# A change to a kernel

A Trainium2 kernel in Tile. Each change is traced through the code before it is run; then its result is given, and at the end why.

## The inputs

From the reference program:

~~~python
D_MODEL = 1024
BATCH = 1
SEQ = 512
DEPTH = 2
N_MIXERS = 2
RMS_EPS = 1e-6
GM_CHUNK = 128
GM_WIDTH = 2 * D_MODEL
GM_GROUPS = 8
GM_GROUP_DIM = GM_WIDTH // GM_GROUPS
RET_QK_DIM = 256
RET_HEADS = D_MODEL // RET_QK_DIM
RET_V_DIM = 2 * D_MODEL // RET_HEADS
RET_CHUNK = 128
ROPE_BASE = 10000.0
D_FF = 4 * D_MODEL
N_A = (DEPTH + 1) // 2
N_B = DEPTH // 2
kernel_name = "hybrid_gmlp_retention_trunk"
_drawn_inputs = setup_inputs
def setup_inputs(seed: int = 0) -> dict:
    key = jax.random.key(seed)
    ks = jax.random.split(key, 16)
    f32 = jnp.float32
    nrm = lambda k, shape, scale: jax.random.normal(k, shape, f32) * scale
    return {
        "x": nrm(ks[0], (BATCH, SEQ, D_MODEL), 1.0),
        "norm_mix_g": 1.0 + nrm(ks[1], (DEPTH, D_MODEL), 0.02),
        "norm_ffn_g": 1.0 + nrm(ks[2], (DEPTH, D_MODEL), 0.02),
        "a_w_in": nrm(ks[3], (N_A, D_MODEL, 2 * GM_WIDTH), D_MODEL ** -0.5),
        "a_b_in": nrm(ks[4], (N_A, 2 * GM_WIDTH), 0.02),
        "a_v_norm_g": 1.0 + nrm(ks[5], (N_A, GM_WIDTH), 0.02),
        "a_w_s": nrm(ks[6], (N_A, GM_GROUPS, GM_CHUNK, GM_CHUNK), GM_CHUNK ** -0.5),
        "a_b_s": 1.0 + nrm(ks[7], (N_A, GM_GROUPS, GM_CHUNK), 0.02),
        "a_w_out": nrm(ks[8], (N_A, GM_WIDTH, D_MODEL), GM_WIDTH ** -0.5),
        "b_w_in": nrm(ks[9], (N_B, D_MODEL, 2 * RET_HEADS * (RET_QK_DIM + RET_V_DIM)), D_MODEL ** -0.5),
        "b_head_norm_g": 1.0 + nrm(ks[10], (N_B, RET_HEADS * RET_V_DIM), 0.02),
        "b_w_out": nrm(ks[11], (N_B, RET_HEADS * RET_V_DIM, D_MODEL), (RET_HEADS * RET_V_DIM) ** -0.5),
        "mlp_w1": nrm(ks[12], (DEPTH, D_MODEL, D_FF), D_MODEL ** -0.5),
        "mlp_w2": nrm(ks[13], (DEPTH, D_FF, D_MODEL), D_FF ** -0.5),
        "final_norm_g": 1.0 + nrm(ks[14], (D_MODEL,), 0.02),
    }
def setup_inputs(seed=0):
    import zlib
    import numpy as np
    out = dict(_drawn_inputs(seed))
    spreads = {}
    factors = {'a_b_in': 2.947,
     'a_v_norm_g': 16.573,
     'a_b_s': 18.127,
     'b_head_norm_g': 147.601,
     'final_norm_g': 23.462,
     'norm_ffn_g': 4.578}
    for name, (base, spread) in spreads.items():
        noise = np.random.default_rng([zlib.crc32(name.encode()), seed]).standard_normal(out[name].shape)
        drawn = base * np.exp(spread * noise) if base else spread * noise
        out[name] = __import__('jax').numpy.asarray(drawn.astype(out[name].dtype))
    for name, factor in factors.items():
        out[name] = (out[name] * factor).astype(out[name].dtype)
    return out
~~~

## The kernel

This version passes the check below.

~~~python
from contextlib import ExitStack
import numpy as np
import concourse.bass as bass
import concourse.tile as tile
from concourse import bass_utils, mybir
from concourse.masks import make_identity
from concourse._compat import with_exitstack
F32 = mybir.dt.float32
F32R = mybir.dt.float32r
I32 = mybir.dt.int32
AF = mybir.ActivationFunctionType
ALU = mybir.AluOpType
PSUM = bass.MemoryType.PSUM
P = 128
T = 512
D = 1024
KD = D // P
NT = T // P
FF = 4096
GW = 2048
H = 4
DK = 256
DV = 512
EPS = 1e-6
GELU_C = 0.7978845608028654
GELU_K = 0.044715
class Raw:
    def __init__(self, src, parts=1):
        self.src, self.parts, self.tile, self.done = src, parts, None, 0
class Piece:
    def __init__(self, raw, view, shape):
        self.raw, self.view, self.shape = raw, view, shape
        self.hi = self.lo = None
def pieces_f(w, rows, cols):
    out = []
    for c in range(cols[0], cols[1], 256):
        raw = Raw(w[rows[0] : rows[1], c : c + 256].rearrange("(k p) n -> p k n", p=P))
        for i in range(2):
            out.append(Piece(raw, (slice(None), slice(None), slice(i * P, (i + 1) * P)), [P, 8, P]))
    return out
def pieces_t(w, rows, cols, parts=1):
    out = []
    for r in range(rows[0], rows[1], 512):
        raw = Raw(w[r : r + 512, cols[0] : cols[1]].rearrange("(k p) n -> p k n", p=P), parts)
        for i in range(2):
            out.append(Piece(raw, (slice(None), slice(2 * i, 2 * i + 2), slice(None)), [P, 2, 512]))
    return out
def pieces_o(w, rows, cols):
    out = []
    for c in range(cols[0], cols[1], 512):
        raw = Raw(w[rows[0] : rows[1], c : c + 512].rearrange("(k p) n -> p k n", p=P))
        for i in range(2):
            out.append(Piece(raw, (slice(None), slice(None), slice(i * 256, (i + 1) * 256)), [P, 4, 256]))
    return out
@with_exitstack
def trunk(ctx, tc, x, norm_mix_g, norm_ffn_g, a_w_in, a_b_in, a_v_norm_g, a_w_s, a_b_s, a_w_out,
          b_w_in, b_head_norm_g, b_w_out, mlp_w1, mlp_w2, final_norm_g, trig, decay, out):
    nc = tc.nc
    ctx.enter_context(tc.manual_schedule())
    keep = ctx.enter_context(tc.tile_pool(name="keep", bufs=1))
    wts = ctx.enter_context(tc.tile_pool(name="wts", bufs=3))
    bigp = ctx.enter_context(tc.tile_pool(name="bigp", bufs=10))
    work = ctx.enter_context(tc.tile_pool(name="work", bufs=2))
    psum = ctx.enter_context(tc.tile_pool(name="psum", bufs=6, space=PSUM))
    RAW_BUFS, LOOK = 2, 3
    def big(shape, dt, name):
        return bigp.tile(shape, dt, tag="big", name=name)
    def tmp(name, tag, bufs=2):
        return work.tile([P, T], F32, tag=tag, name=name, bufs=bufs)
    def zt(name):
        return tmp(name, "z", 4)
    def z2t(name):
        return tmp(name, "z2", 4)
    def acc(name):
        return psum.tile([P, 512], F32, tag="acc", name=name, bufs=6)
    def mis(name):
        return psum.tile([P, 512], F32, tag="mis", name=name, bufs=2)
    def f32(ap):
        return ap.bitcast(F32)
    xT = [keep.tile([P, T], F32, name=f"xT{k}") for k in range(KD)]
    hH = [keep.tile([P, T], F32R, name=f"hH{k}") for k in range(KD)]
    hL = [keep.tile([P, T], F32R, name=f"hL{k}") for k in range(KD)]
    ident = keep.tile([P, P], F32, name="ident")
    onesr = keep.tile([P, P], F32R, name="onesr")
    rows = keep.tile([P, P], F32, name="rows")
    gT = keep.tile([P, 80], F32, name="gT")
    wide = keep.tile([P, D], F32, name="wide")
    rbc, r2bc = wide[:, 0:T], wide[:, T:D]
    r4 = keep.tile([P, NT], F32, name="r4")
    rh4 = keep.tile([P, NT], F32, name="rh4")
    vgh = keep.tile([P, 16], F32, name="vgh")
    make_identity(nc, ident)
    nc.gpsimd.memset(rows, 1.0)
    vecs = [
        norm_mix_g.rearrange("l (k p) -> (l k) p", p=P),
        norm_ffn_g.rearrange("l (k p) -> (l k) p", p=P),
        a_v_norm_g.rearrange("l (k p) -> (l k) p", p=P),
        b_head_norm_g.rearrange("l (k p) -> (l k) p", p=P),
        a_b_in[0:1, 0:GW].rearrange("l (k p) -> (l k) p", p=P),
    ]
    rows2 = keep.tile([16, P], F32, name="rows2")
    nc.scalar.dma_start(out=rows2, in_=vecs[0])
    nc.scalar.copy(out=onesr, in_=rows)
    MIX, FFN, VG, HG, BU = 0, 16, 32, 48, 64
    order, steps, raws, pending = [], [], [], []
    pos = {"raw": 0, "piece": 0, "low": 0, "done": 0}
    def load_part(r):
        if r.tile is None:
            r.tile = wts.tile([P] + list(r.src.shape[1:]), F32, tag="raw", name=f"raw{raws.index(r)}", bufs=RAW_BUFS)
        s = r.src.shape[1] // r.parts
        i = r.done
        nc.sync.dma_start(out=r.tile[:, i * s : (i + 1) * s, :], in_=r.src[:, i * s : (i + 1) * s, :])
        r.done += 1
    def load_raws(upto):
        while pos["raw"] < min(upto, len(raws)):
            r = raws[pos["raw"]]
            while r.done < r.parts:
                load_part(r)
            pos["raw"] += 1
    def prep_tiles(i):
        p = order[i]
        p.hi = wts.tile(p.shape, F32R, tag="wH", name=f"wH{i}", bufs=4)
        p.lo = wts.tile(p.shape, F32R, tag="wL", name=f"wL{i}", bufs=3)
    def prep(upto, low=None):
        low = upto if low is None else low
        while pos["piece"] < min(upto, len(order)):
            p = order[pos["piece"]]
            load_raws(raws.index(p.raw) + RAW_BUFS)
            prep_tiles(pos["piece"])
            nc.scalar.copy(out=p.hi, in_=p.raw.tile[p.view])
            pos["piece"] += 1
        while pos["low"] < min(low, len(order)):
            p = order[pos["low"]]
            nc.vector.tensor_sub(out=p.lo, in0=p.raw.tile[p.view], in1=f32(p.hi))
            pos["low"] += 1
    def launch(g):
        if next(g, "end") != "end":
            pending.append(g)
    def advance():
        for g in list(pending):
            if next(g, "end") == "end":
                pending.remove(g)
    def flush():
        while pending:
            advance()
    def refill():
        n = pos["done"]
        prep(n + (LOOK if n >= 4 else 1), n + (LOOK - 1 if n >= 4 else 1))
    def step(fn, *ps):
        for p in ps:
            order.append(p)
            if p.raw not in raws:
                raws.append(p.raw)
        steps.append((fn, ps))
    def do(fn):
        step(lambda: fn())
    def mm3(ps, ah, al, bh, bl, start, stop):
        nc.tensor.matmul(ps, lhsT=ah, rhs=bh, start=start, stop=False)
        nc.tensor.matmul(ps, lhsT=ah, rhs=bl, start=False, stop=False)
        nc.tensor.matmul(ps, lhsT=al, rhs=bh, start=False, stop=stop)
    state = {}
    def norm_chunk(k, gcol):
        g = gT[:, gcol + k : gcol + k + 1]
        nc.vector.tensor_scalar_mul(hH[k], xT[k], g)
        nc.vector.scalar_tensor_tensor(out=hL[k], in0=xT[k], scalar=g, in1=f32(hH[k]), op0=ALU.mult, op1=ALU.subtract)
        squares(k, gcol)
    def squares(k, gcol):
        if k == 0:
            state["ssq"] = tmp(f"ssq{gcol}", "ssq", 1)
            nc.scalar.activation(state["ssq"], xT[k], AF.Square)
        else:
            sq = tmp(f"sq{gcol}_{k}", "sq")
            nc.scalar.activation(sq, xT[k], AF.Square)
            nc.gpsimd.tensor_tensor(out=state["ssq"], in0=state["ssq"], in1=sq, op=ALU.add)
    def rsqrt(dst, a, n, name):
        y, t = [work.tile([P, n], F32, tag=f"rs{i}_{n}", name=f"{name}_{i}", bufs=2) for i in range(2)]
        nc.vector.tensor_scalar(out=t.bitcast(I32), in0=a.bitcast(I32), scalar1=1, scalar2=None, op0=ALU.logical_shift_right)
        nc.vector.tensor_scalar(out=y.bitcast(I32), in0=t.bitcast(I32), scalar1=-1.0, scalar2=float(0x5F3759DF - (1 << 31)), op0=ALU.mult, op1=ALU.add)
        for i in range(3):
            nc.vector.tensor_mul(t, y, y)
            nc.vector.scalar_tensor_tensor(out=t, in0=t, scalar=0.5, in1=a, op0=ALU.mult, op1=ALU.mult)
            nc.vector.scalar_tensor_tensor(out=dst if i == 2 else y, in0=t, scalar=1.5, in1=y, op0=ALU.subtract, op1=ALU.mult)
    def over_tokens(v):
        return v.unsqueeze(2).broadcast_to([P, NT, P])
    def by_token(v):
        return v.rearrange("p (n j) -> p n j", j=P)
    diag_mask = ident.unsqueeze(1).broadcast_to([P, NT, P])
    def split(src, name):
        tag = "uz" if src.shape[1] == T else "small"
        hi, lo = [work.tile(list(src.shape), F32R, tag=tag, name=f"{name}_{i}", bufs=2) for i in range(2)]
        nc.scalar.copy(out=hi, in_=src)
        nc.vector.tensor_sub(out=lo, in0=src, in1=f32(hi))
        return hi, lo
    def stats(ssq, dst, scale, name):
        hi, lo = split(ssq, f"st_{name}")
        yield
        ps = mis(f"st_{name}")
        nc.tensor.matmul(ps, lhsT=onesr, rhs=hi, start=True, stop=False)
        nc.tensor.matmul(ps, lhsT=onesr, rhs=lo, start=False, stop=True)
        own = tmp(f"own_{name}", "uz")
        a = work.tile([P, NT], F32, tag="ms", name=f"ms_{name}", bufs=2)
        nc.vector.tensor_tensor(out=by_token(own), in0=by_token(ps), in1=diag_mask, op=ALU.mult)
        nc.vector.tensor_reduce(out=a, in_=by_token(own), op=ALU.add, axis=mybir.AxisListType.X)
        nc.vector.tensor_scalar(out=a, in0=a, scalar1=scale, scalar2=EPS, op0=ALU.mult, op1=ALU.add)
        rsqrt(dst, a, NT, f"rs_{name}")
        yield
    def spread(src, dst, name):
        d = []
        for part in split(src, f"sp_{name}"):
            dg = work.tile([P, T], F32R, tag="uz", name=f"dg{len(d)}_{name}", bufs=2)
            nc.vector.tensor_tensor(out=by_token(dg), in0=diag_mask, in1=over_tokens(f32(part)), op=ALU.mult)
            d.append(dg)
        yield
        ps = mis(f"bc_{name}")
        nc.tensor.matmul(ps, lhsT=onesr, rhs=d[0], start=True, stop=False)
        nc.tensor.matmul(ps, lhsT=onesr, rhs=d[1], start=False, stop=True)
        nc.scalar.copy(out=dst, in_=ps)
    def norm(name, wide=True, square=False):
        yield from stats(state["ssq"], r4, 1.0 / D, name)
        if wide:
            yield from spread(r4, rbc, name)
            if square:
                nc.scalar.activation(r2bc, rbc, AF.Square)
    def mm_f(p, ps, bH, bL, ks, last):
        for k in ks:
            mm3(ps, p.hi[:, k, :], p.lo[:, k, :], bH[k], bL[k], k == 0, k == last)
    def mm_o(p, t, ps, bH, bL):
        ts = slice(t * P, (t + 1) * P)
        for k in range(4):
            mm3(ps, p.hi[:, k, ts], p.lo[:, k, ts], bH[:, k, :], bL[:, k, :], k == 0, k == 3)
    def feat(p, bufs, evac, name, behind=None):
        def run(p):
            ps = acc(name)
            mm_f(p, ps, *bufs(), range(8), 7)
            advance()
            refill()
            if behind:
                behind()
            launch(evac(ps))
        step(run, p)
    def feat_late(p, q, evacs, name):
        def run(p, q):
            pa, pb = acc(f"{name}a"), acc(f"{name}b")
            flush()
            for r, ps in ((p, pa), (q, pb)):
                mm_f(r, ps, hH, hL, range(7), 7)
            for r, ps in ((p, pa), (q, pb)):
                mm_f(r, ps, hH, hL, [7], 7)
            advance()
            refill()
            launch(evacs[0](pa))
            launch(evacs[1](pb))
        step(run, p, q)
    def tokens(plist, bufs, evac, name, behind=None, last=None):
        accs = {}
        behind = behind or {}
        def one(i):
            def run(p):
                if i == 0:
                    for n in range(NT):
                        accs[n] = acc(f"{name}_{n}")
                aH, aL = bufs()
                for n in range(NT):
                    s = slice(n * P, (n + 1) * P)
                    for k in range(2):
                        kk = 2 * i + k
                        mm3(accs[n], aH[kk][:, s], aL[kk][:, s], p.hi[:, k, :], p.lo[:, k, :], kk == 0, kk == 7)
                advance()
                refill()
                if i in behind:
                    behind[i]()
                if i == 3:
                    for n in range(NT):
                        launch(evac(n, accs[n]))
            return run
        for i, p in enumerate(plist[:2] if last else plist):
            step(one(i), p)
        if last:
            step(lambda *ps: last(bufs, accs, evac, *ps), *plist[2:])
    def hs():
        return hH, hL
    win = a_w_in[0]
    v_raw, gu, yH, yL, bx = {}, {}, {}, {}, {}
    ssqv = keep.tile([P, NT, 4], F32, name="ssqv")
    rs4 = keep.tile([P, NT], F32, name="rs4")
    xr2 = [big([P, 2, NT, 256], F32, f"xr{b}") for b in range(2)]
    xb = x.rearrange("o (n p) d -> p (o n) d", p=P)
    def load_x(b, h=None):
        s = slice(0, 256) if h is None else slice(h * P, (h + 1) * P)
        nc.sync.dma_start(out=xr2[b // 2][:, b % 2, :, s], in_=xb[:, :, b * 256 + s.start : b * 256 + s.stop])
    def load_a():
        bx["v"] = big([P, GW], F32, "bvb")
        nc.sync.dma_start(out=bx["v"], in_=a_b_in[0, GW : 2 * GW].partition_broadcast(P))
        bx["ws"] = big([P, 2, 8, P], F32, "ws")
        nc.sync.dma_start(out=bx["ws"][:, 0], in_=a_w_s[0].rearrange("g t s -> t g s"))
    def columns(src, lo, hi):
        n = hi - lo
        ps = mis(f"g_t{lo}")
        nc.tensor.transpose(ps[:, 0:n], src[0:n, :], ident[0:n, 0:n])
        nc.vector.tensor_copy(gT[:, lo:hi], ps[:, 0:n])
    def x_chunk(k, first=None):
        ps = mis(f"xt{k}")
        for n in range(NT):
            nc.tensor.transpose(ps[:, n * P : (n + 1) * P], xr2[k // 4][:, k // 2 % 2, n, (k % 2) * P : (k % 2 + 1) * P], ident)
        if first:
            g = gT[:, MIX + k : MIX + k + 1]
            first[0]()
            nc.vector.tensor_scalar_mul(hH[k], ps, g)
            first[1]()
            nc.vector.scalar_tensor_tensor(out=hL[k], in0=ps, scalar=g, in1=f32(hH[k]), op0=ALU.mult, op1=ALU.subtract)
            nc.scalar.copy(out=xT[k], in_=ps)
            squares(k, MIX)
        else:
            nc.scalar.copy(out=xT[k], in_=ps)
            norm_chunk(k, MIX)
    def ws_prep():
        w = bx["ws"]
        for i in range(2):
            ps = mis(f"wst{i}")
            for g in range(4):
                nc.tensor.transpose(ps[:, g * P : (g + 1) * P], w[:, 0, 4 * i + g, :], ident)
            nc.scalar.copy(out=w[:, 1, 4 * i : 4 * i + 4, :], in_=ps.rearrange("p (g t) -> p g t", t=P))
        nc.gpsimd.affine_select(out=w[:, 1], in_=w[:, 1], pattern=[[0, 8], [1, P]], compare_op=ALU.is_ge, fill=0.0, base=0, channel_multiplier=-1)
        bsh = bx["bs"] = w[:, 0]
        nc.sync.dma_start(out=bsh, in_=a_b_s[0].partition_broadcast(P))
        nc.gpsimd.tensor_scalar(out=bsh, in0=bsh, scalar1=0.5, scalar2=None, op0=ALU.mult)
        nc.gpsimd.tensor_scalar(out=vgh, in0=gT[:, VG : VG + 16], scalar1=0.5, scalar2=None, op0=ALU.mult)
    def gelu2(dst, z, z2):
        nc.vector.scalar_tensor_tensor(out=z2, in0=z2, scalar=1.0 / GELU_K, in1=z, op0=ALU.add, op1=ALU.mult)
        nc.scalar.activation(z2, z2, AF.Tanh, scale=GELU_C * GELU_K)
        yield
        nc.vector.scalar_tensor_tensor(out=dst, in0=z2, scalar=1.0, in1=z, op0=ALU.add, op1=ALU.mult)
    def evac_v(j):
        def ev(n, ps):
            if n == 0:
                v_raw[j] = big([P, NT, 512], F32, f"v{j}")
            z, z2 = zt(f"vz{j}_{n}"), z2t(f"vs{j}_{n}")
            nc.vector.scalar_tensor_tensor(out=z, in0=ps, scalar=r4[:, n : n + 1], in1=bx["v"][:, j * 512 : (j + 1) * 512], op0=ALU.mult, op1=ALU.add)
            nc.scalar.activation(z2, z, AF.Square)
            yield
            yield from gelu2(v_raw[j][:, n, :], z, z2)
            nc.scalar.activation(z2, v_raw[j][:, n, :], AF.Square, accum_out=ssqv[:, n, j : j + 1])
        return ev
    def v_stats():
        s = work.tile([P, NT], F32, tag="ms", name="ssv", bufs=2)
        a = work.tile([P, NT], F32, tag="ms2", name="msv", bufs=1)
        nc.vector.tensor_reduce(out=s, in_=ssqv, op=ALU.add, axis=mybir.AxisListType.X)
        nc.vector.tensor_scalar(out=a, in0=s, scalar1=0.25 / GW, scalar2=EPS, op0=ALU.mult, op1=ALU.add)
        rsqrt(rs4, a, NT, "rs_v")
        nc.vector.tensor_scalar_mul(rs4, rs4, 0.5)
        v_scale(0)
    def v_scale(j):
        for n in range(NT):
            v = v_raw[j][:, n, :]
            nc.scalar.activation(v, v, AF.Copy, scale=rs4[:, n : n + 1])
    def evac_u(f):
        def ev(ps):
            j, c = f // 4, f % 4
            if c == 0:
                gu[j] = big([P, 4, T], F32, f"gu{j}")
            z, z2 = zt(f"uz{f}"), z2t(f"us{f}")
            nc.vector.tensor_mul(z, ps, rbc)
            nc.scalar.activation(z, z, AF.Identity, bias=gT[:, BU + f : BU + f + 1])
            nc.scalar.activation(z2, z, AF.Square)
            yield
            yield from gelu2(gu[j][:, c, :], z, z2)
        return ev
    def gate(f):
        j, c, g = f // 4, f % 4, f // 2
        ps = mis(f"sg{f}")
        for n in range(NT):
            nc.tensor.matmul(ps[:, n * P : (n + 1) * P], lhsT=v_raw[j][:, n, c * P : (c + 1) * P], rhs=bx["ws"][:, 1, g, :], start=True, stop=True)
        def gen():
            if c == 0:
                yH[j] = big([P, 4, T], F32R, f"yH{j}")
                yL[j] = big([P, 4, T], F32R, f"yL{j}")
            s = zt(f"sg{f}")
            nc.vector.scalar_tensor_tensor(
                out=s.rearrange("p (n t) -> p n t", t=P),
                in0=ps.rearrange("p (n t) -> p n t", t=P),
                scalar=vgh[:, f : f + 1],
                in1=bx["bs"][:, g : g + 1, :].broadcast_to([P, NT, P]),
                op0=ALU.mult,
                op1=ALU.add,
            )
            nc.gpsimd.tensor_tensor(out=s, in0=s, in1=gu[j][:, c, :], op=ALU.mult)
            yield
            nc.scalar.copy(out=yH[j][:, c, :], in_=s)
            yield
            nc.vector.tensor_sub(out=yL[j][:, c, :], in0=s, in1=f32(yH[j][:, c, :]))
        launch(gen())
    def evac_x(gcol=None, scaled=False):
        def ev(i, ps):
            if scaled:
                t = tmp(f"xs{i}", "uz")
                nc.vector.tensor_mul(t, ps, r2bc)
                nc.vector.tensor_add(xT[i], xT[i], t)
            else:
                nc.vector.tensor_add(xT[i], xT[i], ps)
            if gcol is not None:
                norm_chunk(i, gcol)
        return ev
    def out_piece(p, i, h, name, gcol=None, before=None, behind=None):
        ev = evac_x(gcol)
        def run(p):
            if before:
                before()
            for t in range(2):
                ps = acc(f"{name}{h}_{i}{t}")
                mm_o(p, t, ps, yH[h], yL[h])
                if t == 1:
                    advance()
                    refill()
                    if behind:
                        behind()
                ev(2 * i + t, ps)
        step(run, p)
    def nxt(g, times=1):
        return lambda: [next(g, None) for _ in range(times)]
    nrm = norm("mix0")
    vl = [pieces_t(win, (0, D), (GW + 512 * j, GW + 512 * (j + 1)), parts=4 if j == 0 else 1) for j in range(4)]
    accs0 = {}
    def v0(i):
        def run(p):
            if i == 0:
                for n in range(NT):
                    accs0[n] = acc(f"v0_{n}")
            if i in (1, 2):
                x_chunk(2 * i + 2)
                x_chunk(2 * i + 3)
                prep(i + 2)
            for k in range(2):
                kk = 2 * i + k
                if i == 0 and k == 1:
                    x_chunk(2)
                    x_chunk(3)
                    prep(2)
                if i == 3:
                    prep(5 + k)
                    next(nrm)
                wh, wl = p.hi[:, k, :], p.lo[:, k, :]
                for j, (h, w) in enumerate(((hH, wh), (hH, wl), (hL, wh))):
                    for n in range(NT):
                        nc.tensor.matmul(accs0[n], lhsT=h[kk][:, n * P : (n + 1) * P], rhs=w, start=kk == 0 and j == 0, stop=kk == 7 and j == 2)
                if i == 2 and k == 0:
                    columns(rows, 16, 80)
            if i == 3:
                for n in range(NT):
                    launch(evac_v(0)(n, accs0[n]))
                next(nrm)
        return run
    for i, p in enumerate(vl[0]):
        step(v0(i), p)
    tokens(vl[1], hs, evac_v(1), "v1", {0: nxt(nrm)})
    tokens(vl[2], hs, evac_v(2), "v2", {1: ws_prep})
    tokens(vl[3], hs, evac_v(3), "v3")
    ul = [pieces_f(win, (0, D), (512 * j, 512 * (j + 1))) for j in range(4)]
    ol = [pieces_o(a_w_out[0], (512 * j, 512 * (j + 1)), (0, D)) for j in range(4)]
    def U(j, i, f=None):
        feat(ul[j][i], hs, evac_u(4 * j + i), f"u{j}_{i}", (lambda: gate(f)) if f is not None else None)
    def O(j, i, f=None):
        out_piece(ol[j][i], i, j, "o", FFN if j == 3 else None, behind=(lambda: gate(f)) if f is not None else None)
    do(advance)
    U(0, 0)
    do(v_stats)
    U(0, 1)
    U(0, 2)
    U(0, 3)
    for i in range(4):
        U(1, i, i)
        if i == 1:
            do(lambda: v_scale(1))
    U(2, 0, 4)
    U(2, 1)
    do(lambda: v_scale(2))
    for i in range(4):
        O(0, i)
    U(2, 2, 5)
    U(2, 3, 6)
    U(3, 0, 7)
    U(3, 1)
    do(advance)
    for i in range(4):
        O(1, i, 8 + i)
        if i == 2:
            do(lambda: v_scale(3))
    U(3, 2)
    U(3, 3, 12)
    for i in range(4):
        O(2, i, 13 + i if i < 3 else None)
    do(flush)
    for i in range(4):
        O(3, i)
    aH, aL = {}, {}
    def evac_a(q, i):
        def ev(ps):
            b = 2 * q + i // 4
            if i % 4 == 0:
                aH[b] = big([P, 4, T], F32R, f"aH{q}_{i}")
                aL[b] = big([P, 4, T], F32R, f"aL{q}_{i}")
            h, l = aH[b][:, i % 4, :], aL[b][:, i % 4, :]
            r, s = zt(f"r{i}"), z2t(f"rr{i}")
            nc.scalar.activation(r, ps, AF.Relu)
            nc.scalar.activation(s, r, AF.Square)
            nc.vector.tensor_mul(h, r, r)
            yield
            nc.vector.tensor_sub(out=l, in0=s, in1=f32(h))
        return ev
    def acts(q):
        def get():
            return tuple([d[j][:, c, :] for j in (2 * q, 2 * q + 1) for c in range(4)] for d in (aH, aL))
        return get
    def up(l, q, behind=None, late=False):
        pl = pieces_f(mlp_w1[l], (0, D), (1024 * q, 1024 * (q + 1)))
        behind = behind or {}
        i = 0
        if late:
            feat_late(pl[0], pl[1], (evac_a(q, 0), evac_a(q, 1)), f"up{l}{q}")
            i = 2
        while i < 8:
            feat(pl[i], hs, evac_a(q, i), f"up{l}{q}_{i}", behind.get(i))
            i += 1
    def down(l, q, gcol=None):
        pl = pieces_f(mlp_w2[l], (1024 * q, 1024 * (q + 1)), (0, D))
        ev = evac_x(gcol, True)
        do(flush)
        for i in range(8):
            def evac(ps, i=i):
                ev(i, ps)
                return iter(())
            feat(pl[i], acts(q), evac, f"dn{l}{q}_{i}")
    nrm_f0 = norm("ffn0", square=True)
    up(0, 0, {2: nxt(nrm_f0), 3: nxt(nrm_f0, 2), 5: nxt(nrm_f0)}, late=True)
    up(0, 1)
    down(0, 0)
    up(0, 2)
    down(0, 1)
    up(0, 3)
    down(0, 2)
    down(0, 3, gcol=MIX + 8)
    bw = b_w_in[0]
    QW, KW, VW, GWT = 0, H * DK, 2 * H * DK, 2 * H * DK + H * DV
    nrm1 = norm("mix1")
    tab, qk, vv, pp, oo, gt = {}, {}, {}, {}, {}, {}
    POFF = [0, 512, 896, 1152]
    def load_b():
        tab["t"] = big([P, 4, T], F32, "trg")
        nc.sync.dma_start(out=tab["t"][:, 0:2, :], in_=trig)
        tab["d"] = big([P, H, T], F32, "dec")
        nc.sync.dma_start(out=tab["d"], in_=decay)
    def trig_scaled():
        for i in range(2):
            nc.vector.tensor_mul(tab["t"][:, 2 + i, :], tab["t"][:, i, :], rbc)
    def rope(h, which, pa, pb):
        cos, sin = tab["t"][:, 2, :], tab["t"][:, 3, :]
        if which == 0:
            qk[h] = (big([P, 4, T], F32R, f"qkH{h}"), big([P, 4, T], F32R, f"qkL{h}"))
        m = [zt(f"m{h}{which}{i}") for i in range(4)]
        nc.vector.tensor_mul(m[0], pa, cos)
        nc.vector.tensor_mul(m[3], pa, sin)
        nc.vector.tensor_mul(m[1], pb, sin)
        nc.vector.tensor_mul(m[2], pb, cos)
        nc.gpsimd.tensor_tensor(out=m[0], in0=m[0], in1=m[1], op=ALU.subtract)
        nc.gpsimd.tensor_tensor(out=m[2], in0=m[2], in1=m[3], op=ALU.add)
        yield
        for i, mm in ((0, m[0]), (1, m[2])):
            hi, lo = qk[h][0][:, 2 * which + i, :], qk[h][1][:, 2 * which + i, :]
            nc.scalar.copy(out=hi, in_=mm)
            nc.vector.tensor_sub(out=lo, in0=mm, in1=f32(hi))
    def qk_unit(h, behind=None):
        behind = behind or {}
        for which in range(2):
            c0 = (QW, KW)[which] + h * DK
            pl = pieces_f(bw, (0, D), (c0, c0 + DK))
            got = []
            def evac(ps, which=which, got=got):
                got.append(ps)
                return rope(h, which, *got) if len(got) == 2 else iter(())
            for i in range(2):
                feat(pl[i], hs, evac, f"qk{h}{which}{i}", behind.get(2 * which + i))
    def evac_vv(h):
        def ev(n, ps):
            if n == 0:
                vv[h] = (big([P, NT, DV], F32R, f"vvH{h}"), big([P, NT, DV], F32R, f"vvL{h}"))
            hi, lo = vv[h][0][:, n, :], vv[h][1][:, n, :]
            nc.scalar.activation(hi, ps, AF.Copy, scale=r4[:, n : n + 1])
            nc.vector.scalar_tensor_tensor(out=lo, in0=ps, scalar=r4[:, n : n + 1], in1=f32(hi), op0=ALU.mult, op1=ALU.subtract)
            return iter(())
        return ev
    def scores(h, j):
        if j == 0:
            pp[h] = (big([P, 1280], F32R, f"pH{h}"), big([P, 1280], F32R, f"pL{h}"))
        qh, ql = qk[h]
        n = T - j * P
        ps = mis(f"sc{h}{j}")
        js, iss = slice(j * P, (j + 1) * P), slice(j * P, T)
        for d in range(2):
            mm3(ps[:, :n], qh[:, 2 + d, js], ql[:, 2 + d, js], qh[:, d, iss], ql[:, d, iss], d == 0, d == 1)
        def gen():
            pm = tmp(f"pm{h}{j}", "sq")
            hi, lo = pp[h][0][:, POFF[j] : POFF[j] + n], pp[h][1][:, POFF[j] : POFF[j] + n]
            nc.vector.tensor_mul(pm[:, :n], ps[:, :n], tab["d"][:, h, :n])
            nc.scalar.copy(out=hi, in_=pm[:, :n])
            yield
            nc.vector.tensor_sub(out=lo, in0=pm[:, :n], in1=f32(hi))
        launch(gen())
    def av(h, c):
        if c == 0:
            oo[h] = big([P, 4, T], F32, f"o{h}")
        vhi, vlo = vv[h]
        ph, pl = pp[h]
        ps = mis(f"av{h}{c}")
        cs = slice(c * P, (c + 1) * P)
        for j in range(NT):
            s = slice(POFF[j], POFF[j] + T - j * P)
            mm3(ps[:, j * P :], vhi[:, j, cs], vlo[:, j, cs], ph[:, s], pl[:, s], j == 0, j == NT - 1)
        def gen():
            o = oo[h][:, c, :]
            if c == 0:
                state["ssqh"] = tmp(f"ssqh{h}", "ssq", 1)
                nc.scalar.activation(state["ssqh"], ps, AF.Square)
            else:
                sq = tmp(f"sqh{h}{c}", "sq")
                nc.scalar.activation(sq, ps, AF.Square)
                nc.gpsimd.tensor_tensor(out=state["ssqh"], in0=state["ssqh"], in1=sq, op=ALU.add)
            nc.scalar.activation(o, ps, AF.Copy, scale=gT[:, HG + 4 * h + c : HG + 4 * h + c + 1])
            yield
            yield
            nc.gpsimd.tensor_tensor(out=o, in0=o, in1=gt[h][:, c, :], op=ALU.mult)
        launch(gen())
    def head_norm(h):
        yield from stats(state["ssqh"], rh4, 1.0 / DV, f"h{h}")
        yield from spread(rh4, r2bc, f"h{h}")
    def make_y(h, cs):
        if 0 in cs:
            yH[h] = big([P, 4, T], F32R, f"ryH{h}")
            yL[h] = big([P, 4, T], F32R, f"ryL{h}")
        def gen():
            for c in cs:
                nc.vector.tensor_mul(oo[h][:, c, :], oo[h][:, c, :], r2bc)
                nc.scalar.copy(out=yH[h][:, c, :], in_=oo[h][:, c, :])
            for c in cs:
                nc.vector.tensor_sub(out=yL[h][:, c, :], in0=oo[h][:, c, :], in1=f32(yH[h][:, c, :]))
            return
            yield
        launch(gen())
    def evac_g(h, c):
        def ev(ps):
            if c == 0:
                gt[h] = big([P, 4, T], F32, f"gt{h}")
            z, s = zt(f"gz{h}{c}"), z2t(f"gs{h}{c}")
            nc.vector.tensor_mul(z, ps, rbc)
            nc.scalar.activation(s, z, AF.Sigmoid)
            yield
            nc.gpsimd.tensor_tensor(out=gt[h][:, c, :], in0=z, in1=s, op=ALU.mult)
        return ev
    def v_unit(h, behind=None):
        tokens(pieces_t(bw, (0, D), (VW + h * DV, VW + (h + 1) * DV)), hs, evac_vv(h), f"vv{h}", behind)
    def g_unit(h, behind):
        pl = pieces_f(bw, (0, D), (GWT + h * DV, GWT + (h + 1) * DV))
        for i in range(4):
            feat(pl[i], hs, evac_g(h, i), f"g{h}_{i}", behind.get(i))
    def o_unit(h, gcol=None, behind=None):
        behind = behind or {}
        pl = pieces_o(b_w_out[0], (h * DV, (h + 1) * DV), (0, D))
        for i in range(4):
            out_piece(pl[i], i, h, "ro", gcol, behind=behind.get(i))
    def each(fn, h):
        return {i: (lambda i=i: fn(h, i)) for i in range(4)}
    def finish_head(h):
        g = head_norm(h)
        return {0: nxt(g, 3), 1: nxt(g), 2: lambda: make_y(h, (0, 1)), 3: lambda: make_y(h, (2, 3))}
    v_unit(0, {0: nxt(nrm1), 1: nxt(nrm1, 2), 3: nxt(nrm1)})
    do(trig_scaled)
    qk_unit(0)
    g_unit(0, each(scores, 0))
    qk_unit(1, each(av, 0))
    hn0, sc1 = head_norm(0), each(scores, 1)
    fin = {0: nxt(hn0), 1: nxt(hn0, 2), 2: nxt(hn0), 3: lambda: make_y(0, (0, 1))}
    v_unit(1, {i: (lambda i=i: (sc1[i](), fin[i]())) for i in range(4)})
    av1 = each(av, 1)
    g_unit(1, {0: av1[0], 1: av1[1], 2: lambda: (av1[2](), make_y(0, (2, 3))), 3: av1[3]})
    o_unit(0, behind=finish_head(1))
    for h in (2, 3):
        qk_unit(h)
        v_unit(h, each(scores, h))
        g_unit(h, each(av, h))
        o_unit(h - 1, behind=finish_head(h))
    o_unit(H - 1, gcol=FFN + 8)
    xtok = [None, None]
    r2 = keep.tile([P, NT], F32, name="r2")
    ssf = keep.tile([P, NT, 2], F32, name="ssf")
    ms0 = keep.tile([P, NT], F32, name="ms0")
    def to_tokens(c, n):
        if n == 0:
            xtok[c] = big([P, NT, 512], F32, f"xtok{c}")
        ps = mis(f"tt{c}{n}")
        for k in range(4):
            nc.tensor.transpose(ps[:, k * P : (k + 1) * P], xT[4 * c + k][:, n * P : (n + 1) * P], ident)
        nc.scalar.copy(out=xtok[c][:, n, :], in_=ps)
    nrm_f1 = norm("ffn1", wide=False)
    def s2():
        next(nrm_f1, None)
        nc.vector.tensor_mul(r2, r4, r4)
    def evac_last(q, c):
        def ev(n, ps):
            xv = xtok[c][:, n, :]
            nc.vector.scalar_tensor_tensor(out=xv, in0=ps, scalar=r2[:, n : n + 1], in1=xv, op0=ALU.mult, op1=ALU.add)
            if q == 3:
                nc.scalar.activation(tmp(f"fsq{c}{n}", "sq"), xv, AF.Square, accum_out=ssf[:, n, c : c + 1])
                if c == 0:
                    nc.vector.tensor_scalar(out=ms0[:, n : n + 1], in0=ssf[:, n, 0:1], scalar1=1.0 / D, scalar2=EPS, op0=ALU.mult, op1=ALU.add)
                nc.gpsimd.tensor_tensor(out=xv, in0=xv, in1=wide[:, 512 * c : 512 * (c + 1)], op=ALU.mult)
            return iter(())
        return ev
    def finish(n):
        a = [work.tile([P, 1], F32, tag=f"fa{i}", name=f"fa{i}_{n}", bufs=2) for i in range(3)]
        t, y = [work.tile([P, 1], F32, tag=f"fy{i}", name=f"fy{i}_{n}", bufs=2) for i in range(2)]
        nc.vector.scalar_tensor_tensor(out=a[0], in0=ssf[:, n, 1:2], scalar=1.0 / D, in1=ms0[:, n : n + 1], op0=ALU.mult, op1=ALU.add)
        yield
        nc.vector.tensor_scalar(out=t.bitcast(I32), in0=a[0].bitcast(I32), scalar1=1, scalar2=None, op0=ALU.logical_shift_right)
        nc.vector.tensor_scalar_mul(a[1], a[0], 0.25)
        nc.vector.tensor_scalar_mul(a[2], a[0], 0.0625)
        yield
        nc.vector.tensor_scalar(out=y.bitcast(I32), in0=t.bitcast(I32), scalar1=-1.0, scalar2=float(0x5F3759DF - (1 << 31)), op0=ALU.mult, op1=ALU.add)
        yield
        for i in range(3):
            nc.vector.scalar_tensor_tensor(out=t, in0=y, scalar=a[i], in1=y, op0=ALU.mult, op1=ALU.mult)
            yield
            nc.vector.scalar_tensor_tensor(out=y, in0=t, scalar=3.0, in1=y, op0=ALU.subtract, op1=ALU.mult)
            yield
        o = [zt(f"out{c}{n}") for c in range(2)]
        nc.scalar.activation(o[0], xtok[0][:, n, :], AF.Copy, scale=y)
        nc.sync.dma_start(out=out[0, n * P : (n + 1) * P, 0:512], in_=o[0])
        nc.vector.tensor_scalar_mul(o[1], xtok[1][:, n, :], y)
        nc.sync.dma_start(out=out[0, n * P : (n + 1) * P, 512:1024], in_=o[1])
    def ends(bufs, accs, evac, *ps):
        aH, aL = bufs()
        fins = []
        def go(steps):
            for _ in range(steps):
                for g in list(fins):
                    if next(g, "end") == "end":
                        fins.remove(g)
        for n in range(NT):
            s = slice(n * P, (n + 1) * P)
            for i, p in enumerate(ps):
                for k in range(2):
                    kk = 4 + 2 * i + k
                    mm3(accs[n], aH[kk][:, s], aL[kk][:, s], p.hi[:, k, :], p.lo[:, k, :], False, kk == 7)
            launch(evac(n, accs[n]))
            go(6)
            fins.append(finish(n))
            go(4)
        go(16)
    def down_t(q):
        do(flush)
        for c in range(2):
            tokens(pieces_t(mlp_w2[1], (1024 * q, 1024 * (q + 1)), (512 * c, 512 * (c + 1))), acts(q), evac_last(q, c), f"dt{q}{c}",
                   last=ends if q == 3 and c == 1 else None)
    tt = {2: [(0, 0), (0, 1)], 3: [(0, 2)], 4: [(0, 3)], 5: [(1, 0)], 6: [(1, 1)], 7: [(1, 2), (1, 3)]}
    up(1, 0, {i: (lambda v=v, i=i: ([to_tokens(*a) for a in v], next(nrm_f1) if i == 2 else s2() if i == 3 else None)) for i, v in tt.items()}, late=True)
    def load_gain():
        nc.sync.dma_start(out=wide, in_=final_norm_g.partition_broadcast(P))
        nc.vector.tensor_scalar_mul(wide, wide, 0.125)
    do(load_gain)
    up(1, 1)
    down_t(0)
    up(1, 2)
    down_t(1)
    up(1, 3)
    down_t(2)
    down_t(3)
    for h in range(2):
        load_x(0, h)
        load_part(raws[0])
    load_x(1)
    load_part(raws[0])
    load_part(raws[0])
    load_x(2)
    load_raws(2)
    load_x(3)
    for i in range(1, 5):
        nc.sync.dma_start(out=rows[(i - 1) * 16 : i * 16, :], in_=vecs[i])
    load_a()
    columns(rows2, 0, 16)
    prep_tiles(0)
    for k in range(2):
        p = order[0]
        x_chunk(k, [lambda: nc.scalar.copy(out=p.hi[:, k, :], in_=p.raw.tile[:, k, :]),
                    lambda: nc.vector.tensor_sub(out=p.lo[:, k, :], in0=p.raw.tile[:, k, :], in1=f32(p.hi[:, k, :]))])
    pos["piece"] = pos["low"] = 1
    loaded_b = False
    for fn, ps in steps:
        pos["done"] += len(ps)
        fn(*ps)
        refill()
        if pos["done"] >= 100 and not loaded_b:
            load_b()
            loaded_b = True
    flush()
_INS = ["x", "norm_mix_g", "norm_ffn_g", "a_w_in", "a_b_in", "a_v_norm_g", "a_w_s", "a_b_s", "a_w_out",
        "b_w_in", "b_head_norm_g", "b_w_out", "mlp_w1", "mlp_w2", "final_norm_g"]
_OUTS = [((1, T, D), "float32")]
def _tables():
    f = np.float32
    lin = np.arange(DK // 2, dtype=f) * f(1.0 / (DK // 2 - 1))
    lin[-1] = 1.0
    inv = f(1.0) / np.power(10000.0, lin.astype(np.float64)).astype(f)
    ang = (np.arange(T, dtype=f)[:, None] * inv[None, :]).astype(np.float64)
    trig = np.stack([np.cos(ang).T, np.sin(ang).T], axis=1).astype(f)
    lg = np.log((f(1.0) - f(2.0) ** (f(-5.0) - np.arange(H, dtype=f))).astype(f)).astype(np.float64)
    diff = np.arange(T)[None, :] - np.arange(P)[:, None]
    dec = np.where(diff[None] >= 0, np.exp(lg[:, None, None] * np.maximum(diff, 0)[None]), 0.0)
    dec = (dec * DK**-0.5).astype(f).transpose(1, 0, 2)
    return np.ascontiguousarray(trig), np.ascontiguousarray(dec)
def kernel(**inputs):
    import concourse.bacc as _bacc
    import concourse.tile as _tile
    from concourse.bass_utils import run_bass_kernel_spmd as _run
    nc = _bacc.Bacc("TRN2", target_bir_lowering=False, num_devices=1)
    arrays, args = {}, []
    trig, dec = _tables()
    given = [(n, inputs[n]) for n in _INS] + [("trig", trig), ("decay", dec)]
    for name, a in given:
        a = np.ascontiguousarray(a)
        arrays[f"in_{name}_dram"] = a
        args.append(nc.dram_tensor(f"in_{name}_dram", a.shape, mybir.dt.from_np(a.dtype), kind="ExternalInput").ap())
    for i, (shape, dtype) in enumerate(_OUTS):
        dt = mybir.dt.from_np(np.dtype(dtype))
        args.append(nc.dram_tensor(f"out_{i}_dram", shape, dt, kind="ExternalOutput").ap())
    with _tile.TileContext(nc) as tc:
        trunk(tc, *args)
    r = _run(nc, [arrays], core_ids=[0])
    got = tuple(r.results[0][f"out_{i}_dram"] for i in range(len(_OUTS)))
    return got[0]
~~~

## The check

Each version is built for the chip and then run in the instruction-level simulator with its race detector on. The run must end, and the outputs must be finite and agree with the reference within bounds. A version can fail by a data race, a semaphore race, a deadlock, NaN or inf, wrong values, a read of memory that it has not written, or a refusal by the build. The simulator fills memory that was never written with NaN and refuses most reads of bytes that still belong to an earlier tile. Tile gives a tile its slot at its first write; tiles of one tag take their slots in the order in which the code first writes them, while other ready work may be reordered; a deadlock over slots is found when the kernel is built.

## Change 1, to the kernel above

~~~diff
--- before.py
+++ after.py
@@ -451,7 +451,7 @@
         return run
     for i, p in enumerate(vl[0]):
         step(v0(i), p)
-    tokens(vl[1], hs, evac_v(1), "v1", {0: nxt(nrm)})
+    tokens(vl[1], hs, evac_v(1), "v1", {1: nxt(nrm)})
     tokens(vl[2], hs, evac_v(2), "v2", {1: ws_prep})
     tokens(vl[3], hs, evac_v(3), "v3")
     ul = [pieces_f(win, (0, D), (512 * j, 512 * (j + 1))) for j in range(4)]
@@ -626,7 +626,7 @@
             nc.scalar.activation(o, ps, AF.Copy, scale=gT[:, HG + 4 * h + c : HG + 4 * h + c + 1])
             yield
             yield
-            nc.gpsimd.tensor_tensor(out=o, in0=o, in1=gt[h][:, c, :], op=ALU.mult)
+            nc.vector.tensor_mul(o, o, gt[h][:, c, :])
         launch(gen())
     def head_norm(h):
         yield from stats(state["ssqh"], rh4, 1.0 / DV, f"h{h}")
@@ -652,7 +652,7 @@
             nc.vector.tensor_mul(z, ps, rbc)
             nc.scalar.activation(s, z, AF.Sigmoid)
             yield
-            nc.gpsimd.tensor_tensor(out=gt[h][:, c, :], in0=z, in1=s, op=ALU.mult)
+            nc.vector.tensor_mul(gt[h][:, c, :], z, s)
         return ev
     def v_unit(h, behind=None):
         tokens(pieces_t(bw, (0, D), (VW + h * DV, VW + (h + 1) * DV)), hs, evac_vv(h), f"vv{h}", behind)
~~~

### Trace

1. The hunks, in order.
- Hunk 1: the last `next` on `nrm` moves from behind piece 0 of v1 to behind piece 1. It touches `mis` (2 slots), tag `uz`, `rbc` and `onesr`.
- Hunk 2: in `av`, `o *= gt[h][:, c, :]` moves from GpSimd to VectorE. It touches `oo[h]` and `gt[h]` (tag `big`).
- Hunk 3: in `evac_g`, `gt = z*s` moves from GpSimd to VectorE. It touches tags `z` and `z2`, and `gt[h]`.

2. Counting the calls on `nrm = norm("mix0")`.
- `stats` has two yields and `spread` has one.
- In `v0(3)`, `next(nrm)` at k=0 runs the split. At k=1 it runs the matmuls and `rsqrt`, which write `r4`.
- The call after the four launches runs the first half of `spread`, writing `d[0]` and `d[1]`.
- The fourth call is the moved one: `ps = mis("bc_mix0")`, two matmuls, `nc.scalar.copy(out=dst, in_=ps)`. `nxt` passes a default, so the generator's end raises nothing.
- `tokens` has `last=None`, so i runs 0..3 and `if i in behind` fires once, at i=1.

3. Is `rbc` read before its delayed write? `evac_v` scales with `r4[:, n : n + 1]`, written by call 2, and does not read `rbc`. The first reader of `rbc` is `nc.vector.tensor_mul(z, ps, rbc)` in `evac_u`, at `U(0, 0)`, after all of v1, v2 and v3. The write at v1 piece 1 is ten steps earlier.

4. Do the slots held longer block anything?
- `d[0]` and `d[1]` fill both `uz` slots until the moved matmuls read them. The users of `uz` are `split`, `stats`, `spread` and the scaled `evac_x`. None is traced between v1 piece 0 and piece 1.
- The code in that window is the `mm3` group of piece 1 (kk=2,3), `advance()` (the `evac_v(0)` generators on `z`, `z2`, `v_raw[0]` and `ssqv`), and `refill()` (`wH`, `wL`, `raw`). No `uz` tile appears.
- `mis`: the preceding tiles are `g_t16` and `st_mix0`, and both have their readers traced in v0. The next are `wst0` and `wst1` at v2 piece 1. The allocation order stays st, bc, wst0, wst1.
- The `bc` matmul with `start=True` sits between kk=3 and kk=4 of the open `accs` groups. The Trainium skill, "PSUM — Partial Sum Buffer", states that a first matmul clears bits only in its own bank. `bc` is a [128,512] fp32 tile, a full 2 KiB bank distinct from the four `acc` tiles, so those sums keep accumulating.

5. Legality of hunks 2 and 3. All operands are fp32 SBUF [128,512] views starting at partition 0, so both inputs start in the same quadrant. The in-place form in hunk 2 has output and first input on exactly the same elements. `tensor_mul(out, a, b)` forms the same product as `op=ALU.mult`.

6. Hunk 3: writers and VectorE neighbours.
- `z` is written by VectorE and `s` by the Sigmoid on ScalarE, both before the yield. Tile tracks both reads.
- `gt[h]` gets its slot at the c=0 write, which now stalls the VectorE queue if no `big` slot is free. Does a release it needs sit behind it on that queue?
- h=0, live: trg, dec, vvH0, vvL0, qkH0, qkL0, pH0, and pL0 (written in the same `advance`, just before). That is 8, and gt0 makes 9 of 10.
- h=1, at g piece 1: trg, dec, gt0, o0, qk1 (2), vv1 (2), p1 (2), ryH0 and o1, less the released tiles. qk1's last readers are the `scores(1,3)` matmuls in `v_unit(1)`. vv0 and p0 were released in `qk_unit(1)`. The live set is trg, dec, o0, vv1 (2), p1 (2), ryH0, ryL0, o1, which is 10, provided gt0 is gone.
- That count seems to leave none for gt1, so the order is checked in step 7.

7. Resolving the count.
- gt0's last read is the `av(0,3)` multiply, two advances into `v_unit(1)`.
- `make_y(0,(0,1))` writes ryH0 and ryL0 at v1 piece 3. `av1[0]` writes o1 at g piece 0.
- Tiles first written in order: trg, dec, vv0 (2), qk0 (2), p0 (2), gt0, o0, qk1 (2), p1 (2), ry0 (2), vv1 (2), o1, gt1.
- Live before gt1: trg, dec, o0, p1 (2), ry0 (2), vv1 (2), o1, which is 10. o0 is released only after `make_y(0,(2,3))` at g piece 2, which is VectorE and ScalarE work traced after the gt1 write at piece 1.
- With the write on GpSimd, it could wait while VectorE ran `make_y`. That needs r2bc and o0 and nothing later from GpSimd.
- With the write on VectorE under `tc.manual_schedule()`, `tensor_mul(gt[1][:,0,:], ...)` stands ahead of `tensor_mul(oo[0][:,2,:], ..., r2bc)` in a strict FIFO queue.
- No other tile frees first. p1 and vv1 are read through `av(1,3)`. `av(1,2)` needs the `mis` slot of `av(1,0)`, freed by ScalarE, and `av(1,3)` follows the g piece 3 matmuls. `refill()` at piece 1 traces the `wL` subtraction for piece 3 after the stalled write, so `av(1,3)` never runs.

8. Weighing. Hunk 1 closes and hunk 2 is legal. Hunk 3 places a slot wait ahead of every VectorE instruction that could free a slot. This rests on `manual_schedule` keeping traced order, which is not spelled out. A slot deadlock found at build is expected.

Verdict before the run: it deadlocks (chance of passing: 17 in 100).

### Result

The version deadlocked.

~~~text
DeadlockException: Deadlock detected!
Tile raw69_5627 (needed by I-5628, InstDMACopy from kernel.py::112) is waiting for a slot of tag 'raw' of pool 'wts' (bufs=2); all of that tag's slots are held by raw67_5402, raw68_5515.
Tile gt1_5596 (needed by I-5626, InstTensorTensor from kernel.py::655) is waiting for a slot of tag 'big' of pool 'bigp' (bufs=10); all of that tag's slots are held by dec_4164, o0_5136, o1_5579, pH1_5360, pL1_5361, ryH0_5531, ryL0_5532, trg_4162, vvH1_5539, vvL1_5540.
If the tiles on a line above must be live at the same time, raise bufs= for their tag or give some of them another tag.
  line 832, in kernel: with _tile.TileContext(nc) as tc:
~~~

## Trying a fix

Step 7 found it: `gt1_5596`, written at `kernel.py::655`, waits on VectorE for one of ten `big` slots. Holder `o0_5136` is released only by the later `make_y(0, (2, 3))`. That call must precede the write; launching it at g piece 0 keeps hunk 3 whole.

~~~diff
--- before.py
+++ after.py
@@ -680,5 +680,5 @@
     v_unit(1, {i: (lambda i=i: (sc1[i](), fin[i]())) for i in range(4)})
     av1 = each(av, 1)
-    g_unit(1, {0: av1[0], 1: av1[1], 2: lambda: (av1[2](), make_y(0, (2, 3))), 3: av1[3]})
+    g_unit(1, {0: lambda: (av1[0](), make_y(0, (2, 3))), 1: av1[1], 2: av1[2], 3: av1[3]})
     o_unit(0, behind=finish_head(1))
     for h in (2, 3):
~~~

The `r2bc` copy and all four gated chunks of `o0` are traced in `v_unit(1)`, so `make_y` can finish at g piece 0 and free `o0` before piece 1 writes `gt1`. The count is then nine tiles plus `gt1`, ten in all. Heads 2 and 3 hold at most trg, dec, two each of the previous head's y, p and vv, and o: nine plus gt. The remaining risk is an uncounted wait between ScalarE and VectorE; it looks small. Chance of passing: 90 in 100.

The patched version passed the check.

The run confirms that `gt1` gets its slot once `o0` is finished; the patched version was not run on a chip. The patch cures the fault and keeps all three hunks, giving up only the later place of `make_y(0, (2, 3))`; returning both products to GpSimd would likely also do (not run), but would take hunks 2 and 3 back. "all four gated chunks of `o0` are traced in `v_unit(1)`" is false: chunks 0 and 1 are multiplied in `qk_unit(1)`. All four are still traced before g piece 0. In the count for heads 2 and 3 only y belongs to the previous head; p, vv and o are the head's own, and the total of at most nine plus `gt` stands. No hunk was tested alone.

## Why change 1 failed

The check gives the rule: a tile waits at its first write for a slot of its tag. The Trainium skill, "PSUM — Partial Sum Buffer", states that VectorE's queue is strict FIFO, and `tc.manual_schedule()` keeps the write ahead of `make_y` on it, so a release behind the waiting write never comes. The message's `raw69` line follows from the same stall: `raw67` is last read by the `wL` subtraction for g piece 3, which stands on VectorE behind the write of `gt1`. Before change 1 the write waited on GpSimd while VectorE went on to `make_y`. That `tc.manual_schedule()` keeps traced order is inferred from the result.

On a chip. The build stops while the instructions are being ordered, so no program exists and nothing reaches a chip.

The trace in hindsight. Step 7 decided it: its ten live tiles are those in the message, and its queue order holds. Step 3 is false in "ten steps earlier": ten piece steps and `do(advance)` lie between, so `U(0, 0)` comes twelve steps later. Step 6's first list for h=1 leaves out `ryL0`; its live set of ten includes it. Step 8 rested on an inference about `manual_schedule`, which the result supports. Steps 5 and 8 checked hunk 2 for legality only. Its `nc.vector.tensor_mul(o, o, gt[h][:, c, :])` for `av(1, 0)` is traced in the `advance()` of g piece 2, ahead of the old place of `make_y(0, (2, 3))`, and reads `gt1`. It alone would likely close the same cycle (not run). The patched version removes that too.

To carry over. When an instruction moves to another engine under `tc.manual_schedule()`, count the live tiles of the tag at each first write that it makes or depends on. If the tag is full, check that no read or write of the tile that must free is traced later on the new engine's queue, or waits for an instruction that is.
